# A change to a kernel

A Trainium2 kernel in raw Bass. Each change is traced through the code before it is run; then its result is given, and at the end why.

## The inputs

From the reference program:

~~~python
D_MODEL = 1024
BATCH = 1
SEQ = 256
DEPTH = 2
DEC_BATCH = 1
DEC_SEQ = 1024
PAST_LEN = 256
GRID_W = 64
N_HEADS = 16
HEAD_DIM = D_MODEL // N_HEADS
WIN_H = 8
WIN_W = 16
Q_BW = WIN_W
KEY_BW = 2 * WIN_W
CTX_QBLOCK = 128
D_FF = ((8 * D_MODEL // 3 + 255) // 256) * 256
N_BANDS = 16
PE_DIM = 1 + 2 * N_BANDS
FILT_W = 64
MOD_SHIFT = 0.05
DECAY_MIN = math.log(1e2) / 1.5
DECAY_MAX = math.log(1e2) / 0.3
N_HY = (DEPTH + 1) // 2
N_NA = DEPTH // 2
ALPHA = (2 * DEPTH) ** 0.25
BETA = (8 * DEPTH) ** -0.25
LN_EPS = 1e-5
kernel_name = "hyena_natten_deepnorm_dit_step"
_drawn_inputs = setup_inputs
def setup_inputs(seed: int = 0) -> dict:
    key = jax.random.key(seed)
    ks = iter(jax.random.split(key, 40))
    f32 = jnp.float32
    def nrm(shape, scale):
        return jax.random.normal(next(ks), shape, f32) * scale
    D = D_MODEL
    return {
        "x_prompt": nrm((BATCH, SEQ, D), 1.0),
        "x_sample": nrm((DEC_BATCH, DEC_SEQ, D), 1.0),
        "cache_k": nrm((DEC_BATCH, N_NA, N_HEADS, PAST_LEN, HEAD_DIM), 1.0),
        "cache_v": nrm((DEC_BATCH, N_NA, N_HEADS, PAST_LEN, HEAD_DIM), 1.0),
        "c": nrm((DEC_BATCH, D), 1.0),
        "c_ctx": nrm((D,), 1.0),
        "ada_w": nrm((DEPTH, D, 6 * D), 0.5 * D ** -0.5),
        "ada_b": nrm((DEPTH, 6 * D), 0.02),
        "ln1_g": 1.0 + nrm((DEPTH, D), 0.02),
        "ln1_b": nrm((DEPTH, D), 0.02),
        "ln2_g": 1.0 + nrm((DEPTH, D), 0.02),
        "ln2_b": nrm((DEPTH, D), 0.02),
        "ffn_w_in": nrm((DEPTH, D, 2 * D_FF), D ** -0.5),
        "ffn_w_out": nrm((DEPTH, D_FF, D), BETA * D_FF ** -0.5),
        "hy_w_in": nrm((N_HY, D, 3 * D), D ** -0.5),
        "hy_sconv_w": nrm((N_HY, 3, 3 * D), 3 ** -0.5),
        "hy_sconv_b": nrm((N_HY, 3 * D), 0.02),
        "hy_pe_w1": nrm((N_HY, PE_DIM, FILT_W), PE_DIM ** -0.5),
        "hy_pe_b1": nrm((N_HY, FILT_W), 0.02),
        "hy_pe_w2": nrm((N_HY, FILT_W, FILT_W), FILT_W ** -0.5),
        "hy_pe_b2": nrm((N_HY, FILT_W), 0.02),
        "hy_pe_w3": nrm((N_HY, FILT_W, 2 * D), FILT_W ** -0.5),
        "hy_sin_freq": 1.0 + nrm((N_HY, 2, FILT_W), 0.1),
        "hy_decay": jax.random.uniform(next(ks), (N_HY, 2 * D), f32, DECAY_MIN, DECAY_MAX),
        "hy_bias": nrm((N_HY, D), 1.0),
        "hy_w_out": nrm((N_HY, D, D), BETA * D ** -0.5),
        "na_w_qkv": nrm((N_NA, D, 3 * D), D ** -0.5),
        "na_rpb": nrm((N_NA, N_HEADS, 2 * WIN_H - 1, 2 * WIN_W - 1), 0.1),
        "na_w_out": nrm((N_NA, D, D), BETA * D ** -0.5),
    }
def setup_inputs(seed=0):
    import zlib
    import numpy as np
    out = dict(_drawn_inputs(seed))
    spreads = {}
    factors = {'cache_k': 8.0, 'cache_v': 7.547, 'na_rpb': 64.0}
    for name, (base, spread) in spreads.items():
        noise = np.random.default_rng([zlib.crc32(name.encode()), seed]).standard_normal(out[name].shape)
        drawn = base * np.exp(spread * noise) if base else spread * noise
        out[name] = __import__('jax').numpy.asarray(drawn.astype(out[name].dtype))
    for name, factor in factors.items():
        out[name] = (out[name] * factor).astype(out[name].dtype)
    return out
~~~

## The kernel

This version passes the check below. Parts that the changes do not touch are left out, as marked.

~~~python
import concourse.bass as bass
from concourse import mybir
from collections import namedtuple
from contextlib import ExitStack
import math
import numpy as np
F32 = mybir.dt.float32
F32R = mybir.dt.float32r
BF16 = mybir.dt.bfloat16
ALU = mybir.AluOpType
ACT = mybir.ActivationFunctionType
AX = mybir.AxisListType
D = 1024
KT = D // 128
LS, LP = 1024, 256
TOK = LS + LP
CHUNKS = ((0, 512), (512, 1024), (1024, TOK))
# ... lines 18 to 35 left out
def hyena_natten_step(nc, t):
    ctx = ExitStack()
    with ctx:
        names = [0]
        def sb(name, shape, dt=F32, where=ctx):
            names[0] += 1
            return where.enter_context(nc.sbuf_tensor(f"{name}_{names[0]}", shape, dt))
        def sem(name, where=ctx):
            names[0] += 1
            if where is ctx:
                return ctx.enter_context(nc.semaphore(f"{name}_{names[0]}"))
            handle = nc.alloc_semaphore(f"{name}_{names[0]}")
            stage_sems.append(handle)
            return handle
# ... lines 50 to 142 left out
        with stage() as st:
# ... lines 144 to 197 left out
            dec_ok, pe_k, win_ok, ker_ok, pq_ok, ph_ok, pl_ok, dft, odd_ok, spec_ev, pe_c, mod_ok = [
                sem(n, st) for n in ("dec_ok", "pe_k", "win_ok", "ker_ok", "pq_ok", "ph_ok", "pl_ok", "dft", "odd_ok",
                                 "spec_ev", "pe_c", "mod_ok")]
            coef, xh_ok, xm_ok, xl_p, xl_v = [sem(n, st) for n in ("coef", "xh_ok", "xm_ok", "xl_p", "xl_v")]
            z_ok, conv, cst, s_ok, fold, tr, th_ok, tl_ok, s_out, x0_out, a_in, cb_in, cb_ok, ad_ok = [
                sem(n, st) for n in ("z_ok", "conv", "cst", "s_ok", "fold", "tr", "th_ok", "tl_ok", "s_out", "x0_out",
                                 "a_in", "cb_in", "cb_ok", "ad_ok")]
            a_in = [a_in, sem("a_in1", st)]
# ... lines 206 to 334 left out
            def _(pool):
                pool.memset(meanw[:, :], 1.0 / D)
                pool.memset(eps[:, :], EPS)
                def basis_lo(j):
                    w = basis_width(j)
                    pool.wait_ge(bs_hi, j + 1)
                    pool.tensor_tensor(basis_part(j, 1)[:, 0:w], basis_raw(j), basis_part(j, 0)[:, 0:w].bitcast(F32),
                                       ALU.subtract).then_inc(bs_ok, 1)
                def pq_low(g):
                    pool.wait_ge(ph_ok, g + 1)
                    pool.tensor_tensor(pq_l[g // 10 % 2][:, g % 10, :, :], pq[:, g % 2, :, :],
                                       pq_h[g // 10 % 2][:, g % 10, :, :].bitcast(F32), ALU.subtract).then_inc(pl_ok, 1)
                def w3_low(q):
                    pool.wait_ge(w3_hi, q + 1)
                    pool.tensor_tensor(w3l[q % 2], w3[:, q % 2, :, :], w3h[q % 2].bitcast(F32), ALU.subtract).then_inc(w3_ok, 1)
                def hidden_low(h):
                    c0, c1 = HALVES[h]
                    pool.wait_ge(hs_hi, h + 1)
                    pool.tensor_tensor(hs[64:128, c0:c1], hd2[64:128, c0:c1], hs[64:128, c0:c1].bitcast(F32),
                                       ALU.subtract).then_inc(hs_ok, 1)
# ... lines 355 to 376 left out
                def x_low(k):
                    pool.wait_ge(xm_ok, k + 1)
                    pool.tensor_tensor(xk(k, 1), xr[k // 4][:, k % 4, 1, :], xk(k, 0).bitcast(F32),
                                       ALU.subtract).then_inc(xl_p, 1)
# ... lines 381 to 388 left out
            def _(act):
                def basis_hi(j):
                    act.wait_ge(bs_in[j], 16)
                    act.activation(basis_part(j, 0)[:, 0:basis_width(j)], basis_raw(j), ACT.Copy).then_inc(bs_hi, 1)
# ... lines 393 to 396 left out
                def w3_high(q):
# ... lines 398 to 400 left out
                    act.activation(w3h[q % 2], w3[:, q % 2, :, :], ACT.Copy).then_inc(w3_hi, 1)
# ... lines 402 to 406 left out
                def pq_high(g):
# ... lines 408 to 412 left out
                    act.activation(pq_h[g // 10 % 2][:, g % 10, :, :], pq[:, g % 2, :, :], ACT.Copy).then_inc(ph_ok, 1)
                def odd_half(s):
# ... lines 415 to 417 left out
                    act.activation(odd[s % 2], bank(s)[:, 256:512], ACT.Copy).then_inc(odd_ok, 1)
# ... lines 419 to 428 left out
                def sine(layer, h):
# ... lines 430 to 433 left out
                    else:
                        act.activation(hd2[:, c0:c1], arg[:, c0:c1], ACT.Sin, scale=-TURN).then_inc(sin_ok, 1)
                        act.wait_ge(sin_ok, 2 * layer + h + 1)
                        act.activation(hs[:, c0:c1], hd2[:, c0:c1], ACT.Copy).then_inc(hs_hi, 1)
# ... lines 438 to 480 left out
                def high(i, cc, r):
                    b0, b1, src = TR[r]
                    act.wait_ge(tr, 1 + i * 6 + (3 * cc + r + 1))
                    act.activation(t_h[:, b0:b1, slice(i * 256 + 128 * cc, i * 256 + 128 * cc + 128)],
                                   src[:, 0:128 * (b1 - b0)].rearrange("p (b c) -> p b c", c=128),
                                   ACT.Copy).then_inc(th_ok, 1)
# ... lines 487 to 514 left out
            def _(dve):
                dve.wait_ge(m_in, 64)
                def phase(layer, h):
# ... lines 518 to 528 left out
                    dve.scalar_tensor_tensor(a, c, MAGIC, a, ALU.subtract, ALU.subtract).then_inc(arg_ok, 1)
# ... lines 530 to 537 left out
                def generate(g):
# ... lines 539 to 550 left out
                    dve.tensor_tensor(pq[:, g % 2, 1, :], fwd, tap_b, ALU.subtract).then_inc(pq_ok, 1)
# ... lines 552 to 573 left out
                def x_low(k):
# ... lines 575 to 580 left out
                    if k % 2:
                        dve.wait_ge(xm_ok, k + 1)
                        dve.tensor_tensor(xk(k, 1), r, xk(k, 0).bitcast(F32), ALU.subtract).then_inc(xl_v, 1)
# ... lines 584 to 606 left out
                def low(i, cc, r):
# ... lines 608 to 610 left out
                    dve.tensor_tensor(t_l[:, b0:b1, cs], src[:, 0:128 * (b1 - b0)].rearrange("p (b c) -> p b c", c=128),
                                      t_h[:, b0:b1, cs].bitcast(F32), ALU.subtract).then_inc(tl_ok, 1)
# ... lines 613 to 780 left out
        with stage() as st:
# ... lines 782 to 800 left out
            z_ok, cst, conv, x0_out = [sem(n, st) for n in ("z_ok", "cst", "conv", "x0_out")]
# ... lines 802 to 805 left out
            c_mm, ch_ok, cl_ok, l67_ok, y67_in, h67_ok = [
                sem(n, st) for n in ("c_mm", "ch_ok", "cl_ok", "l67_ok", "y67_in", "h67_ok")]
            g_in, y_out = [sem("g_in0", st), sem("g_in1", st)], [sem("y_out0", st), sem("y_out1", st)]
            pr_ok, y_ok, p_mm = sem("pr_ok", st), sem("y_ok", st), sem("p_mm", st)
            b_in, bh_ok, bl_ok, sx_in, an_ok, yp_ok, ya, yb2, g_ok, ah_ok, al_ok = [
                sem(n, st) for n in ("b_in", "bh_ok", "bl_ok", "sx_in", "an_ok", "yp_ok", "ya", "yb", "g_ok", "ah_ok", "al_ok")]
            sx_in = [sx_in, sem("sx_in1", st)]
# ... lines 813 to 817 left out
            def high_two(act, j):
                c = e0 + 2 + j
                act.wait_ge(w_loaded[c % 2], 16 * (c // 2) + 16)
                act.activation(x2_h[:, j, :], raw[:, c % 2, :], ACT.Copy).then_inc(w_hi, 1)
            def low_two(eng, j):
# ... lines 823 to 825 left out
                eng.tensor_tensor(x2_l[j], raw[:, c % 2, :], x2_h[:, j, :].bitcast(F32),
                                  ALU.subtract).then_inc(w_split, 1)
# ... lines 828 to 878 left out
            def _(pool):
                def add(f, hf):
# ... lines 881 to 883 left out
                    pool.tensor_tensor(y[1], y[1], pr[:, hf, 1, :], ALU.subtract).then_inc(y_ok, 1)
# ... lines 885 to 900 left out
            def _(act):
                def ctx_high(n):
                    act.wait_ge(y_ok, 18 + 2 * (n // 2))
                    act.activation(yc_h[:, n, :], yc[:, n, :], ACT.Copy).then_inc(ch_ok, 1)
# ... lines 905 to 908 left out
                def inverse_high(f):
                    act.wait_ge(b_in, 16 * f + 16)
                    act.activation(piece(ib_h, f), raw_piece(), ACT.Copy).then_inc(bh_ok, 1)
# ... lines 912 to 929 left out
                for j in range(2):
                    act.wait_ge(y67_in, 32)
                    act.activation(wh[:, (e0 + j) % 2, 768:1024], y67[:, j, :], ACT.Copy).then_inc(h67_ok, 1)
# ... lines 933 to 936 left out
                for c in range(8):
# ... lines 938 to 942 left out
                    act.activation(an[:, :], pi[c % 2][1], ACT.Copy).then_inc(an_ok, 1)
# ... lines 944 to 951 left out
                    act.activation(yt[:, LS:TOK], pc[:, 256 * c:256 * c + 256], ACT.Copy).then_inc(yp_ok, 1)
# ... lines 953 to 955 left out
                    act.activation(a_h[:, c, :], yt[:, :], ACT.Copy).then_inc(ah_ok, 1)
            @block.vector
            def _(dve):
# ... lines 959 to 968 left out
                for f in range(10):
# ... lines 970 to 986 left out
                    if f == 8:
                        for j in range(2):
                            dve.wait_ge(h67_ok, j + 1)
                            dve.tensor_tensor(wl[:, (e0 + j) % 2, 768:1024], y67[:, j, :],
                                              wh[:, (e0 + j) % 2, 768:1024].bitcast(F32), ALU.subtract).then_inc(l67_ok, 1)
                    if f < 9:
                        dve.wait_ge(bh_ok, f + 1)
                        dve.tensor_tensor(piece(ib_l, f), raw_piece(), piece(ib_h, f).bitcast(F32),
                                          ALU.subtract).then_inc(bl_ok, 1)
                low_two(dve, 0)
                for n in range(4):
                    dve.wait_ge(ch_ok, n + 1)
                    dve.tensor_tensor(yc_l[:, n, :], yc[:, n, :], yc_h[:, n, :].bitcast(F32), ALU.subtract).then_inc(cl_ok, 1)
                for c in range(8):
# ... lines 1001 to 1006 left out
                    dve.tensor_tensor(yt[:, 1023:511:-1], pi[c % 2][0], an[:, :], ALU.subtract).then_inc(ya, 1)
# ... lines 1008 to 1016 left out
                    dve.tensor_tensor(a_l[:, c, :], yt[:, :], a_h[:, c, :].bitcast(F32), ALU.subtract).then_inc(al_ok, 1)
# ... lines 1018 to 1091 left out
        ORDER = (2, 0, 1)
# ... lines 1093 to 1112 left out
        def qkv_parts(st, e0, place, pg, px, n2, y_out):
# ... lines 1114 to 1119 left out
            c_in = [sem(f"c_in{j}", st) for j in range(4)]
            z_out = [sem(f"z_out{j}", st) for j in range(2)]
            ch_ok, cl_ok, c_out, zf_ok, zh_ok, zl_ok, v_mm, vh_ok, vl_ok, vf_ok = [
                sem(n, st) for n in ("ch_ok", "cl_ok", "c_out", "zf_ok", "zh_ok", "zl_ok", "v_mm", "vh_ok", "vl_ok", "vf_ok")]
            q_e, k_e, b_e, ms_in, ms_ok = [sem(n, st) for n in ("q_e", "k_e", "b_e", "ms_in", "ms_ok")]
# ... lines 1125 to 1202 left out
            def qkv_pool(pool):
                pool.wait_ge(y_out, 16 * 24)
                pool.wait_ge(n2.bc, 3)
                def cache_lo(n):
                    pool.wait_ge(ch_ok, n + 1)
                    pool.tensor_tensor(vwl[:, n, :], (zf, zc)[n // 2][:, n % 2, 0:1024], vwh[:, n, :].bitcast(F32),
                                       ALU.subtract).then_inc(cl_ok, 1)
# ... lines 1210 to 1218 left out
                for k in range(KT):
                    pool.wait_ge(w_hi, EV + k + 1)
                    pool.tensor_tensor(vwl[:, k, :], raw[:, (EV + k) % 2, :], vwh[:, k, :].bitcast(F32),
                                       ALU.subtract).then_inc(w_split, 1)
                for j in range(2):
                    split_lo(pool, EV + 8 + j)
            def qkv_act(act):
# ... lines 1226 to 1228 left out
                for n in range(4):
                    act.wait_ge(c_in[n], 16)
                    act.activation(vwh[:, n, :], (zf, zc)[n // 2][:, n % 2, 0:1024], ACT.Copy).then_inc(ch_ok, 1)
                def tile(i, j, kind):
# ... lines 1233 to 1242 left out
                    if kind == 0:
                        act.activation(blocked(zh[:, j, 0:LS]), zf[:, j, 0:LS].rearrange("p (r j c) -> p r j c", j=4, c=16),
                                       ACT.Copy)
                        act.activation(zh[:, j, LS:TOK], zf[:, j, LS:TOK], ACT.Copy).then_inc(zh_ok, 1)
                    else:
                        act.activation(zh[:, j, :], zf[:, j, :], ACT.Copy).then_inc(zh_ok, 1)
# ... lines 1249 to 1257 left out
                for k in range(KT):
                    c = EV + k
                    act.wait_ge(w_loaded[c % 2], 16 * (c // 2) + 16)
                    act.activation(vwh[:, k, :], raw[:, c % 2, :], ACT.Copy).then_inc(w_hi, 1)
                tile(3, 0, 1)
                tile(3, 1, 1)
                for n in range(20):
# ... lines 1265 to 1267 left out
                    if n in (12, 14, 16):
                        c = n // 2 - 6
                        act.wait_ge(ms_in, 16 * c + 16)
                        act.activation(att[2].rearrange("p a b -> p (a b)")[:, 768 * c:768 * c + 768], m_raw[:, :],
                                       ACT.Copy).then_inc(ms_ok, 1)
# ... lines 1273 to 1278 left out
                    act.activation(zv[m % 2][:, 4 * h:4 * h + 4, 0, :],
                                   pv[h][:, :].rearrange("p (n d) -> p n d", d=128), ACT.Copy).then_inc(vh_ok, 1)
                    if m < 2:
                        act.activation(zf[:, m, 512 * h:512 * h + 512], pv[h][:, :], ACT.Copy).then_inc(vf_ok, 1)
            def qkv_dve(dve):
                def tile(i, j, kind):
                    n = 8 * kind + j
                    dve.wait_ge(zh_ok, i * 2 + (n + 1))
                    if kind == 0:
                        dve.wait_ge(cl_ok, 3 + j)
                        dve.tensor_tensor(blocked(zl[:, j, 0:LS]), zf[:, j, 0:LS].rearrange("p (r j c) -> p r j c", j=4, c=16),
                                          blocked(zh[:, j, 0:LS].bitcast(F32)), ALU.subtract)
                        dve.tensor_tensor(zl[:, j, LS:TOK], zf[:, j, LS:TOK], zh[:, j, LS:TOK].bitcast(F32),
                                          ALU.subtract).then_inc(zl_ok, 1)
                    else:
                        dve.tensor_tensor(zl[:, j, :], zf[:, j, :], zh[:, j, :].bitcast(F32),
                                          ALU.subtract).then_inc(zl_ok, 1)
# ... lines 1296 to 1299 left out
                for n in range(20):
# ... lines 1301 to 1307 left out
                    dve.tensor_tensor(zv[m % 2][:, 4 * h:4 * h + 4, 1, :], pv[h][:, :].rearrange("p (n d) -> p n d", d=128),
                                      zv[m % 2][:, 4 * h:4 * h + 4, 0, :].bitcast(F32), ALU.subtract).then_inc(vl_ok, 1)
            def qkv_first(pe, j, ci, ks=range(KT)):
# ... lines 1311 to 1316 left out
                for k in ks:
                    pe.wait_ge(n2.lo, 8 * ci + k + 1)
                    products(pe, e0 + j, [(k, a_h[:, k, :], a_l[:, k, :], pg[j])], (CHUNKS[ORDER[ci]],),
                             k == 0, k == KT - 1)
            def qkv_pe(pe):
                for j in range(2):
                    for k in range(KT):
                        pe.wait_ge(n2.lo, 16 + k + 1)
                        last = products(pe, e0 + j, [(k, a_h[:, k, :], a_l[:, k, :], pg[j])], (CHUNKS[ORDER[2]],),
                                        k == 0, k == KT - 1)
                    last.then_inc(w_used, 1)
                with pe.Fori(0, 7) as i:
                    for j in range(2):
                        pe.wait_ge(w_split, i * 2 + (e0 + j + 3))
                        pe.wait_ge(zf_ok, i * 2 + (j + 1))
                        products(pe, e0 + j, [(k, a_h[:, k, :], a_l[:, k, :], pg[j]) for k in range(KT)],
                                 CHUNKS).then_inc(w_used, 1)
# ... lines 1334 to 1349 left out
        def stage_rest(layer, e0):
            ef = e0 + E_OUT
            eq = ef + E_FFN
            last_layer = layer == 1
            with stage() as st:
                order2 = ORDER
# ... lines 1356 to 1359 left out
                xt = place("x_t", 0, [128, KT, TOK])
# ... lines 1361 to 1371 left out
                xm_e = place("xm_end", 51200, [128, 2, 512])
                a_f = nc.alloc_sbuf_tensor_at(f"a_hi_f32_l{layer}", [128, KT, TOK], F32, offset=base_a).ap()
                tail = CHUNKS[order2[2]][0]
                diag_e = a_f[:, 0:4, 768:896]
                cm = place("st_in", 101376, [128, 16])
                cv = place("st_var", 101440, [128, 8])
                cd = place("st_sd", 101472, [128, 8])
                cr = place("st_r", 101504, [128, 8])
                acc_a = place("ada_acc", 101536, [128, 10, 2])
                pg = [st.enter_context(nc.psum_tensor(f"ps_r{layer}{g}", [128, 1536], F32)) for g in range(2)]
                px = st.enter_context(nc.psum_tensor(f"ps_x{layer}", [128, 1024], F32))
                x_in = [sem(f"x_in{k}", st) for k in range(KT)]
                xs_ok, coef1, coef2, xa_ok, y_out = [sem(n, st) for n in ("xs_ok", "coef1", "coef2", "xa_ok", "y_out")]
# ... lines 1385 to 1390 stand in the diff
                units1 = [(m, c) for m in range(6) for c in ORDER] + [(m, c) for c in ORDER for m in (6, 7)]
                units2 = [(m, c) for c in order2 for m in range(8)]
                ends1 = {(m, 1): e0 + m + 1 for m in range(8)}
                ends2 = {(3, order2[2]): eq - 2, (7, order2[2]): eq}
                n1, n2 = [NORM(u, e, *[sem(f"n{v}_{f}", st) for f in NORM._fields[2:]])
                          for v, (u, e) in enumerate(((units1, ends1), (units2, ends2)))]
                if not last_layer:
                    qkv_sp_in, qkv_sp, qkv_pool, qkv_act, qkv_dve, qkv_first, qkv_pe = qkv_parts(st, eq, place, pg, px, n2, y_out)
                block = st.enter_context(nc.Block())
                def chunk(ln, ci):
                    return (ORDER if ln is n1 else order2)[ci]
                def width(ln, ci):
                    c0, c1 = CHUNKS[chunk(ln, ci)]
                    return c1 - c0
# ... lines 1405 to 1423 left out
                def _(sp):
                    src = t["x"] if layer == 0 else x_d
                    def load_x(k):
                        sp.dma_start(xt[:, k, :], src[k, :, :]).then_inc(x_in[k], 16)
# ... lines 1428 to 1448 left out
                    def step_in(i, e, r):
                        for j in range(4):
                            load_entry(sp, e + 2 + j, wsrc(at(e + 2 + j - wsh, r, 12)), r, 12)
                            if layer == 0 and r is None and j == 1:
                                sp.wait_ge(n1.stat, 3)
# ... lines 1454 to 1456 left out
                            elif layer == 0 and r is not None:
# ... lines 1458 to 1468 left out
                    if not last_layer:
# ... lines 1470 to 1472 left out
                    for ci in range(3):
                        c0, c1 = CHUNKS[order2[ci]]
                        for k in range(KT):
                            if last_layer:
                                sp.wait_ge(xa_ok, 8 + 8 * ci + k + 1)
                                sp.dma_start(t["y"][k, :, c0:c1], xt[:, k, c0:c1]).then_inc(y_out, 16)
                            else:
# ... lines 1480 to 1482 left out
                                sp.dma_start(x_d[k, :, c0:c1], xt[:, k, c0:c1]).then_inc(y_out, 16)
                    if not last_layer:
# ... lines 1485 to 1487 left out
                def _(pe):
                    def stat(ln, ci):
                        c0, c1 = CHUNKS[chunk(ln, ci)]
                        tiles = width(ln, ci) // 128
# ... lines 1492 to 1497 left out
                        small = pg[1] if last else px
# ... lines 1499 to 1507 left out
                    def means(ln, ci):
                        c0, c1 = CHUNKS[chunk(ln, ci)]
                        if ci == 2:
                            pe.wait_ge(ln.xn, 8 * ci)
                        pe.matmul(px[:, 0:c1 - c0], meanw[:, :], s1[:, c0:c1], start=True, stop=True).then_inc(ln.stat, 1)
                    def spread(ln, ci):
                        pe.wait_ge(ln.dg, ci + 1)
                        w = width(ln, ci)
                        d = (diag if ln is n1 else diag_e)[:, 0:w // 128, :]
                        pe.matmul(px[:, 512:512 + w].rearrange("p (a b) -> p a b", b=128), meanw[:, :], d,
                                  start=True, stop=True).then_inc(ln.bc, 1)
                    def out_unit(m, ci):
                        n = pos(n1, m, ci)
                        c0, c1 = CHUNKS[ORDER[ci]]
# ... lines 1522 to 1547 left out
                    def step_in(i, e, r):
# ... lines 1549 to 1562 left out
                        for j in range(2 if r is None else 0, 4):
# ... lines 1564 to 1569 left out
                            products(pe, e + j, [(k, a_h[:, k, :], a_l[:, k, :], pg[j % 2]) for k in range(KT)],
                                     CHUNKS).then_inc(w_used, 1)
# ... lines 1572 to 1616 left out
                    for ci in range(3):
                        for m in range(8):
# ... lines 1619 to 1625 left out
                            if ci and m == 2:
                                stat(n2, ci - 1)
                            if ci and m == 4:
                                spread(n2, ci - 1)
                    if last_layer:
                        stat(n2, 2)
                        means(n2, 2)
                        spread(n2, 2)
                    else:
                        qkv_first(pe, 0, 0)
                        stat(n2, 2)
# ... lines 1637 to 1644 left out
                def _(act):
                    def square(ln, m, ci):
                        n = pos(ln, m, ci)
                        c0, c1 = CHUNKS[chunk(ln, ci)]
# ... lines 1649 to 1653 left out
                        act.activation(out, xt[:, m, c0:c1], ACT.Square).then_inc(ln.sq, 1)
                    def root(ln, ci):
                        w = width(ln, ci) // 64
                        act.wait_ge(ln.cst, 4 * ci + 4)
                        act.activation(cd[:, 0:w], cv[:, 0:w], ACT.Sqrt, bias=eps[:, :]).then_inc(ln.sd, 1)
                    def modulate(ln, ci, ks):
                        c0, c1 = CHUNKS[chunk(ln, ci)]
                        p = int(c0 >= LS)
                        for k in ks:
                            q = 8 * ci + k
                            act.wait_ge(ln.xn, q + 1)
                            act.activation(a_h[:, k, c0:c1], xt[:, k, c0:c1], ACT.Identity,
# ... lines 1666 to 1668 left out
                            act.activation((xm if ln is n1 else xm_e)[:, q % 2, 0:c1 - c0], xt[:, k, c0:c1], ACT.Identity,
                                           scale=aff[:, 0, k, p:p + 1], bias=aff[:, 1, k, p:p + 1]).then_inc(ln.xm_ok, 1)
                    def final(ci, ks):
                        c0, c1 = CHUNKS[order2[ci]]
                        for k in ks:
                            act.wait_ge(n2.xn, 8 * ci + k + 1)
                            act.activation(xt[:, k, c0:c1], xt[:, k, c0:c1], ACT.Identity, scale=ln_p[:, 4 * layer + 2, k:k + 1],
                                           bias=ln_p[:, 4 * layer + 3, k:k + 1]).then_inc(xa_ok, 1)
                    for k in range(KT):
                        act.wait_ge(x_in[k], 16)
                        if layer == 0:
                            act.activation(xt[:, k, :], xt[:, k, :], ACT.Copy, scale=ALPHA).then_inc(xs_ok, 1)
                        else:
                            act.activation(xt[:, k, :], xt[:, k, :], ACT.Identity, scale=axs[:, 0, k:k + 1],
# ... lines 1683 to 1711 left out
                    def end_high(j):
# ... lines 1713 to 1715 left out
                        act.activation(end_slot(a_h, j), end_raw(c), ACT.Copy).then_inc(w_hi, 1)
                    def step_in(i, e, r):
                        for k in range(2):
                            act.wait_ge(w_used, at(e + 2 * k + 1, r, 12))
                            if not (r is None and k == 0):
# ... lines 1721 to 1727 left out
                            act.activation(hh[:, i % 2, k, :], sg[:, :], ACT.Copy).then_inc(hh_ok, 1)
                            if r == 4 and i == 2 and k == 1:
                                end_high(1)
                            else:
                                split_hi(act, e + 3 + 2 * k, r, 12)
                            if r is None:
                                for n in range(4 * k, 4 * k + 4):
                                    act.activation(xt[:, n, :], xt[:, n, :], ACT.Identity, scale=axs[:, 0, n:n + 1],
                                                   bias=axs[:, 1, n:n + 1]).then_inc(xa_ok, 1)
                                if layer == 0 and k == 0:
                                    act.wait_ge(cb_in, 32)
                                    act.activation(cb[:, :, :], cb[:, :, :], ACT.Silu).then_inc(cb_ok, 1)
                    def step_out(i, e, r):
                        for j in range(2):
# ... lines 1742 to 1747 stand in the diff
                        else:
                            modulate(n2, ci, ks)
                    for ci in range(3):
                        for m in range(8):
                            square(n2, m, ci)
# ... lines 1753 to 1758 stand in the diff
                            if ci == 1 and m >= 4 or ci == 2 and m in (4, 5):
# ... lines 1760 to 1765 stand in the diff
                        qkv_act(act)
                @block.gpsimd
                def _(pool):
                    def add_x(ln, m, ci):
                        n = pos(ln, m, ci)
                        c0, c1 = CHUNKS[chunk(ln, ci)]
                        a = adds(ln, n)
                        if m:
                            pool.wait_ge(ln.acc, n + 1)
                            if a:
                                pool.wait_ge(ln.s1_ok, a)
                            prev = xt[:, 0, c0:c1] if m == 1 else s1[:, c0:c1]
                            pool.tensor_tensor(s1[:, c0:c1], prev, xt[:, m, c0:c1], ALU.add).then_inc(ln.s1_ok, 1)
                    def low(ln, ci, ks):
                        c0, c1 = CHUNKS[chunk(ln, ci)]
                        for k in ks:
# ... lines 1782 to 1784 left out
                            pool.tensor_tensor(a_l[:, k, c0:c1], (xm if ln is n1 else xm_e)[:, q % 2, 0:c1 - c0], a_h[:, k, c0:c1].bitcast(F32),
                                               ALU.subtract).then_inc(ln.lo, 1)
# ... lines 1787 to 1806 left out
                    def step_in(i, e, r):
                        for k in range(2):
                            split_lo(pool, e + 2 + 2 * k, r, 12)
                            if r == 4 and i == 2 and k == 1:
                                split_lo(pool, e + 3 + 2 * k, r, 12)
                                c0, c1 = CHUNKS[order2[0]]
                                pool.wait_ge(hh_ok, 2 * FC)
                                pool.tensor_tensor(hl[:, 0, k, c0:c1], sg[:, c0:c1], hh[:, 0, k, c0:c1].bitcast(F32),
                                                   ALU.subtract).then_inc(hl_e, 1)
                                pool.tensor_tensor(hl[:, 0, k, 0:LS], sg[:, 0:LS], hh[:, 0, k, 0:LS].bitcast(F32),
                                                   ALU.subtract).then_inc(hl_ok, 1)
                                pool.wait_ge(w_split, eq - 1)
                                pool.wait_ge(w_hi, eq)
                                pool.tensor_tensor(end_slot(a_l, 1), end_raw(eq - 1), end_slot(a_h, 1).bitcast(F32),
                                                   ALU.subtract).then_inc(w_split, 1)
                                continue
                            pool.wait_ge(hh_ok, at(2 * i + k + 1, r, 4))
                            pool.tensor_tensor(hl[:, i % 2, k, :], sg[:, :], hh[:, i % 2, k, :].bitcast(F32),
                                               ALU.subtract).then_inc(hl_ok, 1)
                            split_lo(pool, e + 3 + 2 * k, r, 12)
                    def step_out(i, e, r):
                        for j in range(2):
# ... lines 1829 to 1841 stand in the diff
                        low(n2, 2, range(8))
                        qkv_pool(pool)
                @block.vector
                def _(dve):
                    def accumulate(ln, m, ci):
                        n = pos(ln, m, ci)
                        c0, c1 = CHUNKS[chunk(ln, ci)]
                        p = int(c0 >= LS)
                        if ln.units[n] in ln.ends:
                            dve.wait_ge(w_used, ln.ends[ln.units[n]])
                        else:
                            dve.wait_ge(ln.prod, sum(u not in ln.ends for u in ln.units[:n + 1]))
                        tile = layer * 48 + (G1 if ln is n1 else G2) * 8 + m
                        dve.scalar_tensor_tensor(xt[:, m, c0:c1], bank(n, c1 - c0), mod[:, tile, p:p + 1],
                                                 xt[:, m, c0:c1], ALU.mult, ALU.add).then_inc(ln.acc, 1)
                    def add_square(ln, m, ci):
                        n = pos(ln, m, ci)
                        c0, c1 = CHUNKS[chunk(ln, ci)]
# ... lines 1860 to 1866 left out
                    def variance(ln, ci):
                        w = width(ln, ci) // 64
                        if ci == 2:
                            dve.wait_ge(stat_e, 1 + (ln is n2))
                        else:
                            dve.wait_ge(ln.stat, ci + 1)
                        small = pg[1] if ci == 2 else px
# ... lines 1874 to 1877 left out
                        dve.tensor_tensor(cv[:, 0:w], cm[:, w:2 * w], cv[:, 0:w], ALU.subtract).then_inc(ln.cst, 1)
                        dve.wait_ge(ln.cst, 4 * ci + 3)
                        dve.tensor_scalar(cv[:, 0:w], cv[:, 0:w], 0.0, None, ALU.max).then_inc(ln.cst, 1)
                    def inverse(ln, ci):
                        w = width(ln, ci) // 64
                        tiles = w // 2
                        dve.wait_ge(ln.sd, ci + 1)
                        dve.reciprocal(cr[:, 0:w], cd[:, 0:w]).then_inc(ln.rc, 1)
                        dve.wait_ge(ln.rc, ci + 1)
                        if ci:
                            dve.wait_ge(ln.bc, ci)
                        dve.scalar_tensor_tensor((diag if ln is n1 else diag_e)[:, 0:tiles, :], ident[:, :].unsqueeze(1).to_broadcast([128, tiles, 128]),
                                                 float(D), cr[:, 0:w:2].unsqueeze(2).to_broadcast([128, tiles, 128]),
# ... lines 1891 to 1905 stand in the diff
                        for q in range(2):
                            if n or q or r is not None:
                                dve.wait_ge(done, at(2 * n + q + (r is not None), r, 20))
                            dve.tensor_tensor_reduce(out=px[:, :], in0=w[:, :], in1=vec[:, q, :], scale=1.0, scalar=0.0,
                                                     op0=ALU.mult, op1=ALU.add,
                                                     accum_out=acc_a[:, n, q:q + 1]).then_inc(done, 1)
                    if layer == 0:
                        modulation(dve, coef1, layer, SC2, SH2, 4 * layer)
                    for m in range(6):
                        for ci in range(3):
# ... lines 1916 to 1961 left out
                    def step_in(i, e, r):
                        for k in range(2):
                            if layer == 0 and r is not None:
# ... lines 1965 to 1979 left out
                            if r == 4 and i == 2 and k == 1:
                                dve.wait_ge(w_hi, eq - 1)
                                dve.wait_ge(w_split, eq - 2)
                                dve.tensor_tensor(end_slot(a_l, 0), end_raw(eq - 2), end_slot(a_h, 0).bitcast(F32),
                                                  ALU.subtract).then_inc(w_split, 1)
                    def step_out(i, e, r):
# ... lines 1986 to 1989 left out
                        for m in range(8):
# ... lines 1991 to 1996 left out
                            for p, (p0, p1) in enumerate(PARTS):
                                ins = dve.scalar_tensor_tensor(xt[:, m, p0:p1], pg[m % 2][:, p0:p1], gate[:, p:p + 1],
                                                               xt[:, m, p0:p1], ALU.mult, ALU.add)
                            ins.then_inc(out_ok, 1)
                    rounds(step_in, step_out, False)
                    if not last_layer:
# ... lines 2003 to 2023 left out
                    if not last_layer:
# ... lines 2025 to 2028 left out
        with stage() as st:
# ... lines 2030 to 2040 left out
            stat = place("stat", 62464, [128, 4, 4])
# ... lines 2042 to 2048 left out
            kq_in = [sem("kq_in0", st), sem("kq_in1", st)]
            b_in = [sem("bias_in0", st), sem("bias_in1", st)]
            v_in = [sem(f"v_in{n}", st) for n in range(8)]
            bm_ok, turn, turn_v = [sem(n, st) for n in ("bm_ok", "turn", "turn_v")]
            s_mm, sm_ok, p_exp, rr_ok, pn_ok = [sem(n, st) for n in ("s_mm", "sm_ok", "p_exp", "rr_ok", "pn_ok")]
            tl_mm, tc_mm, hl_ok, hc_ok, ll_ok, lc_ok, pv_mm, oh_ok, ol_ok = [
                sem(n, st) for n in ("tl_mm", "tc_mm", "hl_ok", "hc_ok", "ll_ok", "lc_ok", "pv_mm", "oh_ok", "ol_ok")]
# ... lines 2056 to 2080 left out
            def width(u):
                return 640 if local(u) else 256
# ... lines 2083 to 2220 left out
            def _(act):
# ... lines 2222 to 2225 left out
                def high_local(i, u):
# ... lines 2227 to 2229 left out
                    act.activation(p_loc(pth, u), ps_l[u % 2][:, 0:384].rearrange("p (b n) -> p b n", n=128),
                                   ACT.Copy).then_inc(hl_ok, 1)
                def high_ctx(i, g):
# ... lines 2233 to 2235 left out
                    act.activation(p_ctx(pth, g), ps_c[:, :].rearrange("p (b n) -> p b n", n=128),
                                   ACT.Copy).then_inc(hc_ok, 1)
                def out_high(i, g):
                    act.wait_ge(pv_mm, group_at(i, PV0 + g + 1))
                    dst, src = views(a_h, i, g)
                    act.activation(dst, src, ACT.Copy).then_inc(oh_ok, 1)
# ... lines 2242 to 2260 left out
            def _(pool):
                def bias_mask(i, u):
# ... lines 2263 to 2271 left out
                    pool.tensor_tensor(bm[:, u % 2, 256:640].rearrange("p (r c) -> p r c", c=32),
                                       mask[:, 3 * half + BIAS_T[j], :].rearrange("p (r c) -> p r c", c=32),
                                       backwards(bias[:, hh, 4 * half:4 * half + 12, 31 - x:63 - x]),
                                       ALU.subtract).then_inc(bm_ok, 1)
                def norm(i, u):
# ... lines 2277 to 2279 left out
                    pool.tensor_scalar(p, p, stat[:, u % 4, 2:3], 1.0, ALU.mult, ALU.mult).then_inc(pn_ok, 1)
# ... lines 2281 to 2299 left out
            def _(dve):
                def minima(i, u):
# ... lines 2302 to 2311 left out
                    dve.tensor_tensor_reduce(out=pb[:, u % U % 4, 0:w], in0=ps_s[u % 2][:, 0:w], in1=bm[:, u % 2, 0:w],
                                             scale=1.0, scalar=3.0e38, op0=ALU.add, op1=ALU.min,
                                             accum_out=stat[:, u % 4, 0:1]).then_inc(sm_ok, 1)
# ... lines 2315 to 2318 left out
                def low_local(i, u):
                    dve.wait_ge(hl_ok, local_at(i, locals_before(u) + 1))
                    dve.tensor_tensor(p_loc(ptl, u), ps_l[u % 2][:, 0:384].rearrange("p (b n) -> p b n", n=128),
                                      p_loc(pth, u).bitcast(F32), ALU.subtract).then_inc(ll_ok, 1)
                def low_ctx(i, g):
                    dve.wait_ge(hc_ok, group_at(i, g + 1))
                    dve.tensor_tensor(p_ctx(ptl, g), ps_c[:, :].rearrange("p (b n) -> p b n", n=128),
                                      p_ctx(pth, g).bitcast(F32), ALU.subtract).then_inc(lc_ok, 1)
                def out_low(i, g):
# ... lines 2328 to 2330 left out
                    dve.tensor_tensor(dst, src, hi.bitcast(F32), ALU.subtract).then_inc(ol_ok, 1)
# ... lines 2332 to 2379 left out
    ln = np.stack([g[n][l] for l in range(2) for n in ("ln1_g", "ln1_b", "ln2_g", "ln2_b")]).reshape(8, 8, 128)
# ... lines 2381 to 2486 left out
~~~

## The check

Each version is built for the chip and then run in the instruction-level simulator with its race detector on. The run must end, and the outputs must be finite and agree with the reference within bounds. A version can fail by a data race, a semaphore race, a deadlock, NaN or inf, wrong values, a read of memory that it has not written, or a refusal by the build. The simulator fills memory that was never written with NaN and refuses most reads of bytes that still belong to an earlier tile.

## Change 1, to the kernel above

~~~diff
--- before.py
+++ after.py
@@ -1385,6 +1385,7 @@
                 silu, gated, hh_ok, hl_ok, out_mm, out_ok = [
                     sem(n, st) for n in ("silu", "gated", "hh_ok", "hl_ok", "out_mm", "out_ok")]
                 hl_e, stat_e = sem("hl_e", st), sem("stat_e", st)
+                mean_c, sub_p = sem("mean_c", st), sem("sub_p", st)
                 cb_in, cb_ok, aw_in, ad_ok, aw_in2, ad_ok2, md_ok, md_r = [
                     sem(n, st) for n in ("cb_in", "cb_ok", "aw_in", "ad_ok", "aw_in2", "ad_ok2", "md_ok", "md_r")]
                 aw_in = [aw_in, sem("aw_in1", st)]
@@ -1742,6 +1743,10 @@
                             if not (r == 4 and i == 1):
                                 split_hi(act, e + 2 + j, r, 12)
                     rounds(step_in, step_out)
+                    def mean_copy(ci):
+                        act.wait_ge(n2.stat, ci + 1)
+                        w = width(n2, ci)
+                        act.activation(xm_e[:, ci % 2, 0:w], px[:, 0:w], ACT.Copy).then_inc(mean_c, 1)
                     def end_part(ci, ks):
                         if last_layer:
                             final(ci, ks)
@@ -1753,6 +1758,8 @@
                             if ci == 2 and m % 4 == 3 and not last_layer:
                                 split_hi(act, eq + m // 4, used=eq - 2 + 2 * (m // 4))
                             if ci and m == 2:
+                                if last_layer:
+                                    mean_copy(ci - 1)
                                 root(n2, ci - 1)
                             if ci == 1 and m == 3 and not last_layer:
                                 act.wait_ge(coef2, 5)
@@ -1760,6 +1767,8 @@
                                 end_part(ci - 1, range(2 * m - 8, 2 * m - 6))
                     end_part(1, range(4, 6))
                     root(n2, 2)
+                    if last_layer:
+                        mean_copy(2)
                     end_part(1, range(6, 8))
                     end_part(2, range(8))
                     if not last_layer:
@@ -1829,13 +1838,23 @@
                             if not (r == 4 and i == 1):
                                 split_lo(pool, e + 2 + j, r, 12)
                     rounds(step_in, step_out)
+                    def centre(ci, k):
+                        c0, c1 = CHUNKS[order2[ci]]
+                        pool.wait_ge(mean_c, ci + 1)
+                        pool.tensor_tensor(xt[:, k, c0:c1], xt[:, k, c0:c1], xm_e[:, ci % 2, 0:c1 - c0],
+                                           ALU.subtract).then_inc(sub_p, 1)
                     for ci in range(3):
                         for m in range(8):
                             add_x(n2, m, ci)
+                            if last_layer and ci and 3 <= m < 7:
+                                centre(ci - 1, m + 1)
                             if not last_layer and (ci == 1 and m >= 4 or ci == 2 and m == 4):
                                 low(n2, ci - 1, range(2 * m - 8, 2 * m - 6))
                             if not last_layer and ci == 2 and m == 3:
                                 split_lo(pool, eq)
+                    if last_layer:
+                        for k in range(4, 8):
+                            centre(2, k)
                     if not last_layer:
                         split_lo(pool, eq + 1)
                         low(n2, 1, range(2, 8))
@@ -1891,15 +1910,20 @@
                                                  ALU.mult, ALU.mult).then_inc(ln.dg, 1)
                     def normalise(ln, ci, k0):
                         c0, c1 = CHUNKS[chunk(ln, ci)]
+                        shared_out = last_layer and ln is n2
                         if k0 == 0:
                             dve.wait_ge(ln.stat, ci + 1)
                         for k in (k0, k0 + 1):
-                            dve.tensor_tensor(xt[:, k, c0:c1], xt[:, k, c0:c1], px[:, 0:c1 - c0],
-                                              ALU.subtract).then_inc(ln.xc, 1)
+                            if not (shared_out and k >= 4):
+                                dve.tensor_tensor(xt[:, k, c0:c1], xt[:, k, c0:c1], px[:, 0:c1 - c0],
+                                                  ALU.subtract).then_inc(ln.xc, 1)
                         if k0 == 0:
                             dve.wait_ge(ln.bc, ci + 1)
                         for k in (k0, k0 + 1):
-                            dve.wait_ge(ln.xc, 8 * ci + k + 1)
+                            if shared_out and k >= 4:
+                                dve.wait_ge(sub_p, 4 * ci + k - 3)
+                            else:
+                                dve.wait_ge(ln.xc, (4 if shared_out else 8) * ci + k + 1)
                             dve.tensor_tensor(xt[:, k, c0:c1], xt[:, k, c0:c1], px[:, 512:512 + c1 - c0],
                                               ALU.mult).then_inc(ln.xn, 1)
                     def ada_row(n, w, vec, done, r=None):
~~~

### Trace

1. The diff, hunk by hunk.
- Hunk 1: two new stage semaphores, `mean_c` and `sub_p`.
- Hunk 2: ScalarE helper `mean_copy(ci)` waits on `n2.stat >= ci + 1`, copies `px[:, 0:w]` (PSUM) into `xm_e[:, ci % 2, 0:w]` and increments `mean_c`.
- Hunks 3 and 4: in the last layer it is called before `root(n2, ci - 1)` at `m == 2` for chunks 0 and 1, and after `root(n2, 2)` for chunk 2.
- Hunk 5: GpSimd helper `centre(ci, k)` subtracts the `xm_e` slot from `xt[:, k, c0:c1]` for k = 4..7 and increments `sub_p`.
- Hunk 6: in `normalise`, VectorE skips the subtraction for k >= 4, waits on `sub_p` instead, and the `xc` threshold becomes `4 * ci + k + 1`.

2. Shapes and operands. `order2 = (2, 0, 1)` gives widths 256, 512 and 512 for ci = 0, 1, 2. `px` is `[128, 1024]` fp32, so columns 0:512 (2 KiB) form one bank, called A here, and columns 512:1024 form bank B. `xm_e` is `[128, 2, 512]`, and slots 0, 1, 0 with w <= 512 fit. ScalarE may read PSUM. `centre` touches only `xt` and `xm_e`, both in SBUF, so GpSimd never sees a PSUM operand. The semaphore total cannot be formed from the printed lines; two more are allocated per `stage_rest` call.

3. Counts. `mean_c` reaches 1, 2, 3 for ci = 0, 1, 2. `centre(ci - 1, m + 1)` for m = 3..6 gives k = 4..7, so `sub_p` runs 1..4 for chunk 0, 5..8 for chunk 1 and 9..12 for chunk 2. The VectorE wait `4 * ci + k - 3` gives 1 for (0, 4), 7 for (1, 6) and 12 for (2, 7), all matching. `n2.xc` now gains four per chunk (k = 0..3): (0, 0) needs 1, (1, 0) needs 5, (2, 3) needs 12. `xn` still counts eight per chunk, so `8 * ci + k + 1` in `final` holds. Other waits on `n2.xc`, if any, are left out.

4. What does `n2.stat >= ci + 1` mean? `means` increments `stat` by a matmul into `px[:, 0:c1 - c0]`. `variance` waits on `ln.stat >= ci + 1` for ci < 2 with `small = px`, and on `stat_e` for ci = 2 with `small = pg[1]`. The end loop on TensorE calls `stat(n2, ci - 1)` and no separate `means` for chunks 0 and 1, and `normalise` takes the same `stat >= ci + 1` before reading the mean. So one count releases both the mean reader and the small-statistics reader for ci < 2. The mean is written before `mean_copy` reads it, by the same wait `normalise` uses.

5. Can `mean_copy(0)` and `variance(n2, 0)` run together? Both wait on `n2.stat >= 1`. `mean_copy(0)` stands before `root(n2, 0)`, which holds the wait `act.wait_ge(ln.cst, 4 * ci + 4)`, so that wait does not order it against `variance`. ScalarE reads bank A. The read of `small` in `variance` (lines 1874 to 1877) is left out, so its bank is not printed. `spread` later overwrites `px[:, 512:512 + w]` while the mean occupies `px[:, 0:w]` with w up to 512, the whole of bank A for chunk 1. The small statistics and the mean of chunk 1 are valid on the same count, so for ci = 1 they cannot both lie in bank A: the small values lie in bank B. For ci = 0 the width of 256 leaves the place open by arithmetic, and the deciding line is not printed.

6. Can `mean_copy(ci)` overlap VectorE's subtraction reading bank A? The Trainium skill, page "PSUM — Partial Sum Buffer", says two engines on one bank and quadrant collide even when both only read. For ci = 0 and 1, the copy precedes `root` on ScalarE. `inverse` waits on `ln.sd >= ci + 1`, incremented by `root`. The same page calls the ScalarE queue strict FIFO, so `sd` follows the copy in that queue. Whether `normalise(n2, ci, 0)` is issued after `inverse(n2, ci)` is in lines 2003 to 2023, left out. `normalise(…, 0)` waits on `bc >= ci + 1`, which needs `dg` from `inverse`; on an in-order VectorE queue `inverse` must therefore come earlier, or the passing kernel would hang. For chunks 0 and 1 the chain copy, `root`, `sd`, `inverse`, subtraction closes the suspicion.

7. The same question for ci = 2. Here the order is reversed: `root(n2, 2)` comes first, then `mean_copy(2)`, which waits on `n2.stat >= 3`. That count comes from `means(n2, 2)`, after `pe.wait_ge(ln.xn, 16)`. VectorE's `normalise(n2, 2, 0)` begins with `dve.wait_ge(ln.stat, 3)` and then reads `px[:, 0:512]` for k = 0 and 1. `inverse(n2, 2)` only follows `root`, which precedes the copy. The copy increments only `mean_c`, which only GpSimd waits on, and VectorE first meets that chain at `sub_p >= 9`, for k = 4. The subtractions for k = 0..3 are thus unordered against ScalarE's read of `px[:, 0:512]`: two engines, bank A, all four quadrants, released by one matmul's completion. This is a bank conflict.

8. Is that point reached? `means(n2, 2)` needs `xn >= 16`. `xn` for chunk 1, k >= 4, needs `sub_p` 5..8, hence `mean_c >= 2`, given at ci = 2, m = 2 on ScalarE. `root(n2, 2)` needs `stat(n2, 2)`, which TensorE issues before `means`. `end_part(1, range(6, 8))` now sits behind `stat >= 3` and needs only `xn >= 16`. On GpSimd `centre(0, 4)` follows `add_x(n2, 3, 1)` and blocks `add_x(n2, 4, 1)` until `mean_c >= 1`; that needs `stat(n2, 0)`, issued on TensorE at ci = 1, m = 2, which depends on chunk 0 only. VectorE's interleaving is left out; the printed waits show no cycle.

9. Slot and bank reuse. `mean_copy(2)` rewrites slot 0, last read by `centre(0, 7)`. Chain: `sub_p >= 4`, VectorE multiply, `xn >= 16`, `means`, `stat >= 3`, copy. Ordered. `means(n2, 2)` overwrites bank A after `mean_copy(1)` through `mean_c >= 2`, `sub_p`, `xn >= 16`. The corresponding wait for chunk 1's mean is in lines 1492 to 1507, left out. `centre` writes `xt[:, k]` after the squares and sums of that chunk, which `stat` consumed before `mean_c` rose. Whether `xm_e` at offset 51200 overlaps a buffer still live in the last layer, where it was unused before, cannot be read from the printed placements.

10. Weighing. Counts, shapes and engine rules close, and the values would be the same subtraction. The one fault the printed lines show is step 7: ScalarE's `mean_copy(2)` and VectorE's subtractions both start on `n2.stat >= 3` and read one PSUM bank with no ordering on any schedule. The unseen items (bank of `small` for ci = 0, aliasing of `xm_e`) would also surface as races, and earlier. The forecast is a failure by a PSUM bank conflict, with a pass possible only if read against read is tolerated or an unprinted wait orders the pair.

Verdict before the run: it fails with a data race (chance of passing: 30 in 100).

### Result

The version failed with a data race.

~~~text
PsumBankConflict: PSUM bank conflict (core 0): Activation READ(ps_x1) and the earlier DVE READ(ps_x1) both use PSUM bank 6, partitions 0-31, and nothing orders them: the earlier instruction is DVE instruction #2535 and engine Activation is only synchronized with DVE instructions through #2531.
Prior Instruction I-32412 : DVE TensorTensor out=[dt.float32@x_t_l1_24592_set+1792:[[10240, 128], [1, 512]]] in=[dt.float32@x_t_l1_24592_set+1792:[[10240, 128], [1, 512]], dt.float32@ps_x1_set:[[1024, 128], [1, 512]]] op=AluOpType.subtract  update:S[n1_xc_318]++1
Current Instruction I-31179 : ACT Activation wait:S[n1_stat_312]>=3 out=[dt.float32@xm_end_l1_24604_set:[[1024, 128], [1, 512]]] in=[dt.float32@ps_x1_set:[[1024, 128], [1, 512]], 0, 1, 0] func=ActivationFunctionType.Copy  update:S[mean_c_280]++1
~~~

## Trying a fix

Step 7 found it. The Activation wait `n1_stat_312 >= 3` marks `mean_copy(2)`; DVE #2535 is the chunk-2 subtraction for k = 1 (1792 = 1280 + 512), with Activation synchronized only through #2531. The subtraction must follow the copy, so `normalise` needs `mean_c`.

~~~diff
--- before.py
+++ after.py
@@ -1914,4 +1914,6 @@
                         if k0 == 0:
                             dve.wait_ge(ln.stat, ci + 1)
+                            if shared_out:
+                                dve.wait_ge(mean_c, ci + 1)
                         for k in (k0, k0 + 1):
                             if not (shared_out and k >= 4):
~~~

Every last-layer subtraction now follows ScalarE's copy of the same mean, so bank 6 has one reader at a time. The copy needs `root` and `stat`, both already needed before the subtraction can finish its path, so no cycle is visible: `inverse` must precede `normalise`, since `bc` depends on it. Counts and storage stay unchanged. The remaining risk is a fault in `centre(2, k)` or the final stores that the earlier stop hid. Chance of passing: 88 in 100.

The patched version passed the check.

The pass confirms that the wait removes the conflict in the simulator; the patched version was not run on a chip. It cures the fault, giving up the overlap of chunk 2's first subtractions with the copy. "Every last-layer subtraction" is too wide: those of `n1` skip the wait. "The copy needs `root`" holds for chunk 2 alone. "The subtraction must follow the copy": either order would separate the reads.

## Why change 1 failed

The rule is the one that step 6 takes from the Trainium skill, page "PSUM — Partial Sum Buffer": two engines on one bank and quadrant collide even when both only read. Before the change no printed ScalarE line in `stage_rest` read `px`, so VectorE's wait on the matmul's count was enough. A chip would be harmed too whenever the two reads overlap in time: readers mostly get wrong data and the run ends with status 1004.

The trace in hindsight. The forecast was right, and step 7 decided it. The counts of step 3 recompute. The message settles step 10's doubt: read against read is refused, and no unprinted wait ordered the pair.

Step 8's "depends on chunk 0 only" fits the data of `stat(n2, 0)`, but not `mean_c >= 1`: on ScalarE `mean_copy(0)` stands after `square(n2, 2, 1)`, which reads chunk 1. Step 10's "would also surface as races" is too sure, since a copy over a live buffer can be ordered.

Steps 5, 6, 8 and 9 rested partly on left-out lines. The patched version leaves all three copies where they stood and still uses `xm_e`, so its pass clears the doubts over the bank of `small`, the aliasing of `xm_e` and other waits on `n2.xc`, for the simulator alone. It also ran to the end, which supports step 8's finding of no cycle even with the added wait. It does not test step 6's chain, because the wait on `mean_c` orders chunks 0 and 1 as well; that chain is supported only by the failing run, whose reported conflict is at ci = 2.

To carry over. When a change makes a second engine read or write a PSUM bank, check for every trip, the separately written last one included, that a semaphore chain orders it against the other engine's accesses to the same bank and quadrant; a shared wait on the producing matmul does not order two later accesses against each other.
